# A change to a kernel

A Trainium2 kernel in raw Bass. Each change is traced through the code before it is run; then its result is given, and at the end why.

## The inputs

From the reference program:

~~~python
D_MODEL = 1024
BATCH = 1
SEQ = 128
DEPTH = 4
DEC_BATCH = 1
DEC_SEQ = 256
PAST_LEN = 128
GRID_W = 64
N_MIXERS = 4
N_LAYERS_POOL = (DEPTH + 3) // 4
N_LAYERS_SSD = (DEPTH + 2) // 4
N_LAYERS_CONV = (DEPTH + 1) // 4
N_LAYERS_ATTN = DEPTH // 4
N_MOD = 6
EPS = 1e-6
POOL_WINDOWS = (2, 4, 8, 16)
POOL_GROUP = D_MODEL // len(POOL_WINDOWS)
SSD_D_INNER = 2 * D_MODEL
SSD_HEAD_DIM = 64
SSD_HEADS = SSD_D_INNER // SSD_HEAD_DIM
SSD_GROUPS = 8
SSD_STATE = 128
SSD_CONV = 3
SSD_CHUNK = 128
SSD_GN = SSD_GROUPS * SSD_STATE
SSD_CONV_DIM = SSD_D_INNER + 2 * SSD_GN
SSD_IN_DIM = SSD_D_INNER + SSD_CONV_DIM + 2 * SSD_HEADS
CONF_KERNEL = 31
ATTN_HEADS = 8
ATTN_KV_HEADS = 2
ATTN_HEAD_DIM = 128
ROPE_THETA = 10000.0
Q_BLOCK = 128
FFN_DIM = 2816
FFN_CONV = 3
kernel_name = 'hybrid_diffusion_prefix_trunk_step'
~~~

The reference program's inputs, by name, type and shape:

~~~text
x_prompt: float32 [1, 128, 1024]
x_sample: float32 [1, 256, 1024]
state_ssd: float32 [1, 1, 2, 32, 64, 128]
cache_k: float32 [1, 1, 128, 2, 128]
cache_v: float32 [1, 1, 128, 2, 128]
c: float32 [1, 1024]
c_ctx: float32 [1024]
w_mod: float32 [4, 1024, 6144]
b_mod: float32 [4, 6144]
norm_g: float32 [4, 4, 1024]
pool_w: float32 [1, 4, 256, 256]
pool_scale: float32 [1, 1024]
ssd_w_in: float32 [1, 1024, 6208]
ssd_conv_w: float32 [1, 3, 4096]
ssd_conv_b: float32 [1, 4096]
ssd_dt_bias: float32 [1, 2, 32]
ssd_a_log: float32 [1, 2, 32]
ssd_d: float32 [1, 2, 32]
ssd_norm_g: float32 [1, 2048]
ssd_w_out: float32 [1, 2048, 1024]
conf_w_in: float32 [1, 1024, 2048]
conf_b_in: float32 [1, 2048]
conf_dw: float32 [1, 31, 1024]
conf_dw_b: float32 [1, 1024]
conf_ln_g: float32 [1, 1024]
conf_ln_b: float32 [1, 1024]
conf_w_out: float32 [1, 1024, 1024]
conf_b_out: float32 [1, 1024]
attn_w_qkv: float32 [1, 1024, 1536]
attn_q_g: float32 [1, 128]
attn_k_g: float32 [1, 128]
attn_w_o: float32 [1, 1024, 1024]
ffn_w_in: float32 [4, 1024, 5632]
ffn_dw: float32 [4, 3, 5632]
ffn_dw_b: float32 [4, 5632]
ffn_w_out: float32 [4, 2816, 1024]
~~~

## The kernel

This version passes the check below. Parts that the changes do not touch are left out, as marked.

~~~python
from contextlib import ExitStack
import numpy as np
import concourse.bass as bass
from concourse import mybir
F32 = mybir.dt.float32
F32R = mybir.dt.float32r
BF16 = mybir.dt.bfloat16
ALU = mybir.AluOpType
ACT = mybir.ActivationFunctionType
AX = mybir.AxisListType
P = 128
D = 1024
KD = D // P
CTX, LAT = 128, 256
LAT0 = CTX + 1
COLS = CTX + 1 + LAT + 1
AT = [0, LAT0, LAT0 + P]
# ... lines 18 to 27 left out
INNER = 2048
SSD_HEADS, HEAD = 32, 64
GROUPS, STATE = 8, 128
HPG = SSD_HEADS // GROUPS
GW = HPG * HEAD
KI = INNER // P
CONV_TILES = KI + 2 * GROUPS
NDT = 2 * SSD_HEADS
SCAN_LAG = 3
SCAN_SLOTS = SCAN_LAG + 1
C_SLOTS = 3
# ... lines 39 to 63 left out
AH, AKV, AD = 8, 2, 128
REP = AH // AKV
PAST = 128
# ... lines 67 to 71 left out
A_COS, A_SIN, A_PERM, A_G, A_V, A_ALL = 0, LAT, 2 * LAT, 2 * LAT + AD, 2 * LAT + AD + 2, 2 * LAT + AD + 2 + AKV * AD
# ... lines 73 to 88 left out
MOD_BYTES = 8 * D
# ... lines 90 to 93 left out
def plan():
    order = [Linear("pool", 2)]
    for l in range(DEPTH):
        if l == 1:
            order += [Linear("ssd_conv", CONV_TILES), Linear("ssd_dt", 1, KD * NDT), Linear("ssd_z", KI),
                      Linear("ssd_out", KI)]
# ... lines 100 to 116 left out
def mod_plan():
# ... lines 118 to 122 left out
    slot, uses, before, last, count = [], [], [], {}, {}
    for n, vectors in enumerate(phases):
        for i in range(MOD_PIECES * len(vectors)):
            if n == 0 or n == 1 and i < MOD_PIECES:
                s = len(slot) % START_SLOTS
# ... lines 128 to 130 left out
            slot.append(s)
            uses.append(count[s])
            before.append(last.get(s))
            last[s] = len(slot) - 1
    return phases, slot, uses, before
def build_trunk(nc, a, out):
    lin, order, owner, dve_at = plan()
    phases, mod_slot, mod_uses, mod_before = mod_plan()
    chunks = len(owner)
    with ExitStack() as ctx:
        def sb(name, shape, dt=F32, stack=ctx):
            return stack.enter_context(nc.sbuf_tensor(name, shape, dt))
# ... lines 143 to 148 stand in the diff
        h_lo = sb("h_lo", [P, KD, COLS], F32R)
        wk = sb("wk", [P, 2, D])
        stage = sb("stage", [P, 2, KD, P])
        raw = sb("raw", [P, SLOTS, WIDE])
# ... lines 153 to 163 stand in the diff
        tri = sb("tri", [P, 2, P])
        modc = sb("modc", [P, 2, 6, 2, KD])
        coef = sb("coef", [P, 2, 4, 2, KD])
        gains = sb("gains", [P, DEPTH, 4, KD])
        b_mod = sb("b_mod", [P, DEPTH, 6, KD])
# ... lines 169 to 172 left out
        dt_rows = sb("dt_rows", [P, 2, NDT])
        ssd_cols = sb("ssd_cols", [P, 3, KI])
# ... lines 175 to 182 left out
        with ExitStack() as part:
# ... lines 184 to 187 left out
        with ExitStack() as part:
            pool_m = sb("pool_m", [P, len(WINDOWS), POOL_W], F32, part)
            h_rows = sb("h_rows", [P, 3, D], F32, part)
            mod_more = sb("mod_more", [P, START_SLOTS - 2, 2 * D], F32, part)
        with ExitStack() as part:
            mod_base = sb("mod_base", [P, MOD_SLOTS - 2, 2 * D], F32, part)
        with ExitStack() as part:
            sb("g_under", [P, KF, 2, COLS], F32, part)
            mod_acc = sb("mod_acc", [P, 2 * D], F32, part)
        with ExitStack() as part:
            mod_y = []
            for i, count in enumerate((2, 3, 2)):
                with ExitStack() as under:
                    m = sb(f"mod_y{i}", [P, count, 2 * D], F32, under)
                mod_y += [(m, k) for k in range(count)]
                sb(f"mod_y_under{i}", [P, KI, COLS], F32, part)
        with ExitStack() as part:
            zt = sb("zt", [P, KI, COLS], F32, part)
            xbc = sb("xbc", [P, CONV_TILES, COLS], F32, part)
            state0 = sb("state0", [P, 2, 2, GW], F32, part)
            dtv = sb("dtv", [P, 3, NDT], F32, part)
            shift = sb("shift", [P, 3, NDT], F32, part)
            ident_r = sb("ident_r", [P, P], F32R, part)
            outside = sb("outside", [P, 2, P], F32R, part)
        with ExitStack() as part:
            y_hi = sb("y_hi", [P, KI, COLS], F32R, part)
            sb("y_between", [P, KI, COLS], F32, part)
            y_lo = sb("y_lo", [P, KI, COLS], F32R, part)
        with ExitStack() as part:
# ... lines 217 to 224 left out
        with ExitStack() as part:
            attn_tab = sb("attn_tab", [P, A_ALL], F32, part)
            qkv = sb("qkv", [P, QK, COLS], F32, part)
            q_turned = sb("q_turned", [P, AH, LAT], F32, part)
            k_all = sb("k_all", [P, AKV, PAST + LAT], F32, part)
            v_rows = sb("v_rows", [P, 3, AKV * AD], F32, part)
            rot_sin = sb("rot_sin", [P, 2, LAT], F32, part)
# ... lines 232 to 234 left out
            prob = sb("prob", [P, 2, PAST + LAT], F32, part)
            prob_t = sb("prob_t", [P, 2, PAST + LAT], F32, part)
            row_max = sb("row_max", [P, 2], F32, part)
            neg_max = sb("neg_max", [P, 2], F32, part)
            row_sum = sb("row_sum", [P, 2], F32, part)
            inv_sum = sb("inv_sum", [P, 2], F32, part)
        glu_dram = nc.dram_tensor("glu_dram", [CONV_PE, P, GLU_W], F32, kind="Internal").ap()
# ... lines 242 to 255 stand in the diff
        pooled_v = [flat_stage[:, k * 512:k * 512 + COLS] for k in range(2)]
        x_end = by_dir(flat_wk[:, 1536:2048])
        state_new = by_dir(flat_stage[:, 0:512])
        to_end = flat_stage[:, 512:704].rearrange("p (c h) -> p c h", c=3)
        full_decay = flat_stage[:, 704:896].rearrange("p (c h) -> p c h", c=3)
        state1 = [[under_h_lo[:, 2 * k + d, AT[1]:AT[1] + GW] for d in range(2)] for k in range(2)]
        dt_columns = flat_stage[0:NDT, 1408:1408 + COLS]
        ssd_sq = flat_wk[:, 0:4 * COLS].rearrange("p (s n) -> p s n", s=4)
        ssd_sum = flat_stage[:, 0:COLS]
        ln_sq = flat_wk[:, 0:4 * CONVOLVED].rearrange("p (s n) -> p s n", s=4)
        ln_std = flat_stage[:, 0:CONVOLVED]
        ln_inv = flat_stage[:, 512:512 + CONVOLVED]
        pair = [ctx.enter_context(nc.psum_tensor(f"pair{i}", [P, 1024], F32)) for i in range(4)]
# ... lines 269 to 338 left out
        dt_act = sem("dt_act")
        xbc_ready = sem("xbc_ready")
        s_turned = sem("s_turned")
        s_copied = sem("s_copied")
        s_cum = sem("s_cum")
# ... lines 344 to 349 stand in the diff
        s_cs = sem("s_cs")
        s_state = sem("s_state")
        s_taken = sem("s_taken")
        s_y = sem("s_y")
        s_out = sem("s_out")
# ... lines 355 to 410 left out
        EVAC_CONF = KI + 1
# ... lines 412 to 442 left out
        def seg_bank(u, d):
            return bank((2, 3, 7)[(2 * u + d) % 3])
# ... lines 445 to 474 left out
        class Chain:
            def __init__(self, engine, semaphore):
                self.engine, self.sem, self.n = engine, semaphore, 0
            def did(self, ins):
                ins.then_inc(self.sem, 1)
                self.n += 1
                return self.n
            def wait(self, n=None):
                self.engine.wait_ge(self.sem, self.n if n is None else n)
        @block.sync
        def _(sp):
# ... lines 486 to 501 left out
            def load_gate(t):
                sp.wait_ge(weighed, event(t, 0))
                sp.wait_ge(row_stored[t % 2], 16 * (t // 2 + 1))
                sp.dma_start(gb[:, :, :].rearrange("p s n -> p (s n)"),
                             rows_dram[t:1 + t, :].broadcast_to([P, 2 * D])).then_inc(gb_loaded, 16)
# ... lines 507 to 518 left out
            sp.dma_start(rowc[:, :], a["pool_scale"].broadcast_to([P, D])).then_inc(pool_scale_loaded, 16)
# ... lines 520 to 522 left out
            for to, name in ((taps, "taps"), (ssd_taps, "ssd_taps"), (dt_rows, "dt_rows"), (ssd_cols, "ssd_cols")):
                sp.dma_start(to[tuple(slice(None) for _ in to.shape)], a[name]).then_inc(tables_loaded, 16)
# ... lines 525 to 531 left out
            def scan_traffic():
# ... lines 533 to 544 left out
                sp.wait_ge(s_taken, 3 * (GROUPS - 1) + 1)
                sp.dma_start(out["state"][:, :, (GROUPS - 1) * GW:], state_new).then_inc(state_stored, 16)
                sp.wait_ge(state_stored, 16 * GROUPS)
                sp.wait_ge(s_out, 3 * GROUPS)
            def g_read(i):
                return (MOD_BYTES * (i + 1) - 1) // (8 * COLS)
            for n, s in enumerate(order[1:], 1):
# ... lines 552 to 582 left out
                elif s.name == "ssd_out":
# ... lines 584 to 591 left out
                    sp.wait_ge(y_lo_ready, KI)
# ... lines 593 to 597 left out
                elif s.name == "conf_in":
                    load_to(s.n0 + 10)
                    load_gate(4)
                    sp.dma_start(rowc[:, :], a["conf_out_b"].broadcast_to([P, D])).then_inc(rowc_loaded, 16)
# ... lines 602 to 641 left out
        def _(pool):
# ... lines 643 to 676 left out
            def scan_pool():
                for g, c, u, v in steps():
                    pool.wait_ge(s_copied, u + 1)
                    xt = turned[u % SCAN_SLOTS][:, P:P + GW].rearrange("p (h q) -> p h q", h=HPG)
                    if u:
                        pool.wait_ge(s_state, u)
                    for d in state_dirs(c):
                        h0 = d * SSD_HEADS + g * HPG
                        ins = pool.tensor_tensor(x_end[:, d, :].rearrange("p (h q) -> p h q", h=HPG), xt,
                                                 to_end[:, c, h0:h0 + HPG].unsqueeze(2).broadcast_to([P, HPG, HEAD]),
                                                 ALU.mult)
                    ins.then_inc(s_xend, 1)
                    if c:
                        for d in range(2):
                            pool.wait_ge(s_cexp, 2 * v + d + 1)
                            cs = c_scaled[v % C_SLOTS][:, d, :].rearrange("p (h i) -> p h i", h=HPG)
                            c0 = AT[c]
                            pool.tensor_tensor(cs, cs, xbc[:, KI + GROUPS + g, c0:c0 + P].unsqueeze(1).broadcast_to(
                                [P, HPG, P]), ALU.mult).then_inc(s_cs, 1)
            def ssd_end():
                n0 = lin["ssd_out"].n0
                for m in range(KI):
                    low_to(n0 + SLOTS + max(0, m - 6) // 2)
                    pool.wait_ge(y_sq_ready, m + 1)
                    if m == 1:
                        pool.wait_ge(state_stored, 16 * GROUPS)
                        pool.tensor_tensor(ssd_sum, ssd_sq[:, 0, :], ssd_sq[:, 1, :], ALU.add).then_inc(y_sq_added, 1)
                    elif m:
                        pool.wait_ge(y_sq_added, m - 1)
                        pool.tensor_tensor(ssd_sum, ssd_sum, ssd_sq[:, m % 4, :], ALU.add).then_inc(y_sq_added, 1)
                low_to(n0 + KI)
            def conf_pool():
# ... lines 709 to 716 left out
                for m in range(KD):
                    low_to(n0 + 2 * m + 5)
                    pool.wait_ge(evac, EVAC_CONF + 2 * m + 2)
                    for c0, w, k in STREAMS:
                        pool.tensor_tensor(glu[:, m, CGAP_AT[k]:CGAP_AT[k] + w], linear_half[:, m % HALF_SLOTS, c0:c0 + w],
                                           gate_half[:, m % HALF_SLOTS, c0:c0 + w], ALU.mult).then_inc(glu_ready, 1)
                    low_to(n0 + 2 * m + 6)
            def rope_pool():
                n0 = lin["qk"].n0
                pool.wait_ge(attn_loaded, 32)
                for i, t in enumerate(QK_ORDER):
                    low_to(n0 + i + 5)
                    pool.wait_ge(qk_normed, i + 1)
                    to = q_turned[:, t, :] if t < AH else k_all[:, t - AH, PAST:]
                    pool.tensor_tensor(to, qkv[:, t, LAT0:LAT0 + LAT], attn_tab[:, A_COS:A_COS + LAT],
# ... lines 732 to 753 left out
        def _(act):
# ... lines 755 to 867 left out
            def ssd_conv():
                s = lin["ssd_conv"]
                for j in range(CONV_TILES):
                    act.wait_ge(w_used, s.n0 + j + 1)
                    act.activation(xbc[:, j, :], tile_bank(j)[:, 0:COLS], ACT.Identity, scale=ssd_taps[:, j, 1:2],
# ... lines 873 to 876 left out
                    if j:
                        act.wait_ge(conv_done, s.conv0 + j)
                        act.activation(xbc[:, j - 1, :], xbc[:, j - 1, :], ACT.Silu).then_inc(xbc_ready, 1)
                act.wait_ge(conv_done, s.conv0 + CONV_TILES)
                act.activation(xbc[:, CONV_TILES - 1, :], xbc[:, CONV_TILES - 1, :], ACT.Silu).then_inc(xbc_ready, 1)
# ... lines 882 to 886 left out
            def dt_prepare():
                act.activation(rowc[:, 960:1024], dt_rows[:, 1, :], ACT.Exp).then_inc(dt_act, 1)
                act.wait_ge(w_used, lin["ssd_dt"].n0 + 1)
                act.activation(dt_columns, bank(7)[0:NDT, 0:COLS], ACT.Copy).then_inc(evac, 1)
# ... lines 891 to 893 left out
                act.activation(rowc[:, 576:768], rowc[:, 384:576], ACT.Exp, scale=-1.0).then_inc(dt_act, 1)
                for m in range(1, KI):
# ... lines 896 to 899 left out
                    if m == 6:
                        act.wait_ge(z_dt, DT_DVE - 1)
                        act.activation(to_end, to_end, ACT.Exp).then_inc(dt_act, 1)
                        act.activation(full_decay, full_decay, ACT.Exp).then_inc(dt_act, 1)
                        act.wait_ge(dt_pe, 3)
                        act.activation(cum_rows[:, :, :], bank(4)[:, 0:3 * P].rearrange("p (c i) -> p c i", c=3),
                                       ACT.Copy).then_inc(dt_act, 1)
            def scan_act():
                for g, c, u, v in steps():
                    if c:
                        if v >= C_SLOTS:
                            act.wait_ge(s_y, latent_step(v - C_SLOTS) + 1)
                        for d in range(2):
                            act.wait_ge(s_cum, 2 * u + d + 1)
                            act.activation(c_scaled[v % C_SLOTS][:, d, :], seg_bank(u, d), ACT.Exp).then_inc(s_cexp, 1)
                    for d in range(2):
                        act.wait_ge(s_seg, 2 * u + d + 1)
                        if u >= SCAN_SLOTS:
                            act.wait_ge(s_y, u - SCAN_SLOTS + 1)
                        to = decay[u % SCAN_SLOTS][:, d, :]
                        for h in range(HPG):
                            hs = slice(h * P, (h + 1) * P)
                            col = d * SSD_HEADS + g * HPG + h
                            ins = act.activation(to[:, hs], seg_bank(u, d)[:, hs], ACT.Exp, bias=shift[:, c, col:col + 1])
                        ins.then_inc(s_exp, 1)
            def ssd_end():
                n0 = lin["ssd_out"].n0
                for m in range(KI):
# ... lines 928 to 930 left out
                    act.activation(ssd_sq[:, m % 4, :], xbc[:, m, :], ACT.Square).then_inc(y_sq_ready, 1)
                    act.activation(y_hi[:, m, :], xbc[:, m, :], ACT.Identity, scale=ssd_cols[:, 2, m:m + 1]
                                   ).then_inc(y_hi_ready, 1)
                    round_to(n0 + SLOTS + max(0, m - 6) // 2)
                round_to(n0 + KI)
# ... lines 936 to 938 left out
            def conf_mix():
# ... lines 940 to 953 left out
                for m in range(2 * KD):
                    if m and conv_behind(m - 1) is not None:
# ... lines 956 to 983 left out
                act.activation(ln_std, bank(7)[:, 0:CONVOLVED], ACT.Sqrt, scale=1.0 / D,
# ... lines 985 to 1073 left out
            act.dma_start(gb[:, :, :].rearrange("p s n -> p (s n)"),
                          rows_dram[0:1, :].broadcast_to([P, 2 * D])).then_inc(gb_loaded, 16)
# ... lines 1076 to 1110 left out
        def _(vec):
            ch = Chain(vec, dve)
# ... lines 1113 to 1124 left out
            def mod_vector(i):
# ... lines 1126 to 1132 left out
                vec.tensor_tensor(modc[:, l % 2, v, :, :], mod_turned[:, i % 2, :, 0:2].rearrange("p t s -> p s t"),
                                  b_mod[:, l, v, :].unsqueeze(1).broadcast_to([P, 2, KD]), ALU.add).then_inc(mod_done, 1)
            def coefficient(l, part):
# ... lines 1136 to 1138 left out
                if part % 2 == 0:
                    vec.scalar_tensor_tensor(out=coef[:, l % 2, part, :, :], in0=modc[:, l % 2, v, :, :], scalar=1.0,
                                             in1=gain, op0=ALU.add, op1=ALU.mult).then_inc(coef_ready, 1)
# ... lines 1142 to 1159 left out
            def weigh(t, c):
                e, s = event(t, c), STREAM[c]
                to = wk[:, e % 2, :]
# ... lines 1163 to 1166 left out
                if t in (0, 4):
                    vec.wait_ge(rowc_loaded if t else pool_scale_loaded, 16)
                    vec.tensor_tensor(to, src, rowc[:, :], ALU.add if t else ALU.mult).then_inc(pre_ready, 1)
# ... lines 1170 to 1173 left out
                vec.tensor_tensor(to, src, gb[:, s, :], ALU.mult).then_inc(weighed, 1)
            def residual(t, c):
                e, i = event(t, c), squares(t, c, 0)
                invert(i)
                if t == 2:
                    ch.did(vec.tensor_tensor(inv[:, i:i + 1], inv[:, i:i + 1], ssd_inv[:, c:c + 1], ALU.mult))
                    ch.wait()
                vec.wait_ge(weighed, e + 1)
                vec.scalar_tensor_tensor(out=x[:, c, :], in0=wk[:, e % 2, :], scalar=inv[:, i:i + 1], in1=x[:, c, :],
                                         op0=ALU.mult, op1=ALU.add).then_inc(x_ready, 1)
# ... lines 1184 to 1251 left out
            def ffn_in(l):
                s = lin[f"ffn_in{l}"]
                p0 = l * PAIRS
                for j in range(FFN_TILES):
# ... lines 1256 to 1258 left out
                    vec.scalar_tensor_tensor(out=acc[:, j % 4, 1:COLS], in0=b[:, 0:COLS - 1], scalar=taps[:, l, j, 0:1],
                                             in1=acc[:, j % 4, 1:COLS], op0=ALU.mult, op1=ALU.add).then_inc(tap_first, 1)
# ... lines 1261 to 1265 left out
                    vec.scalar_tensor_tensor(out=acc[:, j % 4, 0:COLS - 1], in0=b[:, 1:COLS], scalar=taps[:, l, j, 2:3],
                                             in1=acc[:, j % 4, 0:COLS - 1], op0=ALU.mult, op1=ALU.add).then_inc(conv_done, 1)
# ... lines 1268 to 1281 left out
            def ssd_conv():
                s = lin["ssd_conv"]
                for j in range(CONV_TILES):
# ... lines 1285 to 1287 left out
                    vec.scalar_tensor_tensor(out=xbc[:, j, 1:COLS], in0=b[:, 0:COLS - 1], scalar=ssd_taps[:, j, 0:1],
                                             in1=xbc[:, j, 1:COLS], op0=ALU.mult, op1=ALU.add).then_inc(tap_first, 1)
                    vec.wait_ge(tap_first, c + 1)
                    vec.scalar_tensor_tensor(out=xbc[:, j, 0:COLS - 1], in0=b[:, 1:COLS], scalar=ssd_taps[:, j, 2:3],
                                             in1=xbc[:, j, 0:COLS - 1], op0=ALU.mult, op1=ALU.add).then_inc(conv_done, 1)
                    low_to(s.n0 + j + 5)
                low_to(lin["ssd_z"].n0 + 4)
            def dt_prepare():
# ... lines 1296 to 1300 left out
                r, v, mag, e, q = (rowc[:, j * 192:(j + 1) * 192] for j in range(5))
                v3 = v.rearrange("p (c h) -> p c h", c=3)
                vec.wait_ge(dt_pe, 1)
                link(vec.tensor_tensor(v3, bank(6)[:, 0:192].rearrange("p (c h) -> p c h", c=3),
                                       dt_rows[:, 0, :].unsqueeze(1).broadcast_to([P, 3, NDT]), ALU.add))
# ... lines 1306 to 1308 left out
                link(vec.tensor_scalar(r, e, 2.0, None, ALU.add))
# ... lines 1310 to 1313 left out
                for k in (13, 11, 9, 7, 5, 3):
                    link(vec.scalar_tensor_tensor(out=q, in0=q, scalar=1.0 / k, in1=mag, op0=ALU.add, op1=ALU.mult))
                link(vec.scalar_tensor_tensor(out=q, in0=q, scalar=1.0, in1=r, op0=ALU.add, op1=ALU.mult))
                link(vec.tensor_scalar(v, v, 0.0, None, ALU.max))
                flat_dt = dtv[:, :, :].rearrange("p c h -> p (c h)")
                link(vec.scalar_tensor_tensor(out=flat_dt, in0=q, scalar=2.0, in1=v, op0=ALU.mult, op1=ALU.add))
                link(vec.scalar_tensor_tensor(out=adt, in0=rowc[:, 960:1024].unsqueeze(1).broadcast_to([P, 3, NDT]),
                                              scalar=-1.0, in1=dtv[:, :, :], op0=ALU.mult, op1=ALU.mult))
                assert n[0] == DT_ADT
                link(vec.tensor_scalar(log_dt, flat_dt, DT_LEAST, None, ALU.max))
# ... lines 1324 to 1330 stand in the diff
                cum = bank(5)[:, 0:192].rearrange("p (c h) -> p c h", c=3)
                total = bank(5)[:, 192:384].rearrange("p (c h) -> p c h", c=3)
                vec.wait_ge(dt_act, 3)
                ch.did(vec.tensor_copy(full_decay, total))
                ch.did(vec.scalar_tensor_tensor(out=shift[:, :, :], in0=cum, scalar=-1.0,
                                                in1=log_dt.rearrange("p (c h) -> p c h", c=3), op0=ALU.mult, op1=ALU.add))
                ch.wait()
                link(vec.tensor_tensor(to_end, full_decay, cum, ALU.subtract))
                low_to(lin["ssd_z"].n0 + 10)
                vec.wait_ge(dt_act, 6)
                link(vec.tensor_tensor(to_end, to_end, dtv[:, :, :], ALU.mult))
                for d in range(2):
# ... lines 1343 to 1348 stand in the diff
                skip = ssd_cols[:, 0, :]
                ch.did(vec.tensor_tensor(skip, skip, ssd_cols[:, 1, :], ALU.add))
                ch.wait()
                def output(g, c, u):
                    vec.wait_ge(s_y, u + 1)
                    c0 = AT[c]
                    for t in range(2):
                        k = 2 * g + t
                        ins = vec.scalar_tensor_tensor(
                            out=xbc[:, k, c0:c0 + P], in0=xbc[:, k, c0:c0 + P], scalar=skip[:, k:k + 1],
                            in1=bank(4 + u % 2)[:, t * P:(t + 1) * P], op0=ALU.mult, op1=ALU.add)
                        if t:
                            ins.then_inc(s_out, 1)
                        else:
                            ch.did(ins)
                def take_state(g, c, u):
# ... lines 1365 to 1371 left out
                    h0 = d * SSD_HEADS + g * HPG
# ... lines 1373 to 1376 left out
                    n = ch.did(vec.tensor_tensor(
                        state1[g % 2][d].rearrange("p (h q) -> p h q", h=HPG),
                        state0[:, g % 2, d, :].rearrange("p (h q) -> p h q", h=HPG),
                        full_decay[:, c, h0:h0 + HPG].unsqueeze(2).broadcast_to([P, HPG, HEAD]), ALU.mult))
                    ch.wait(n)
                    vec.tensor_tensor(state1[g % 2][d], state1[g % 2][d], bank(6)[:, d * GW:(d + 1) * GW],
                                      ALU.add).then_inc(s_taken, 1)
                for g, c, u, v in steps():
# ... lines 1385 to 1387 left out
                    vec.tensor_copy(turned[u % SCAN_SLOTS][:, 0:P + GW], bank(u % 2)[:, 0:P + GW]).then_inc(s_copied, 1)
                    if u:
                        take_state(*ALL_STEPS[u - 1][:3])
                    for d in range(2):
                        vec.wait_ge(s_exp, 2 * u + d + 1)
                        w = decay[u % SCAN_SLOTS][:, d, :].rearrange("p (h i) -> p h i", h=HPG)
                        vec.tensor_tensor(w, w, bank(u % 2)[:, P + GW:].unsqueeze(1).broadcast_to([P, HPG, P]),
# ... lines 1395 to 1400 left out
            def ssd_end():
                n0 = lin["ssd_out"].n0
                vec.wait_ge(s_out, 3 * GROUPS)
                vec.wait_ge(s_y, 3 * GROUPS)
                def y_low(m):
                    vec.wait_ge(y_hi_ready, m + 1)
                    vec.scalar_tensor_tensor(out=y_lo[:, m, :], in0=xbc[:, m, :], scalar=ssd_cols[:, 2, m:m + 1],
                                             in1=y_hi[:, m, :].bitcast(F32), op0=ALU.mult, op1=ALU.subtract
                                             ).then_inc(y_lo_ready, 1)
                for m in range(KI):
                    vec.tensor_tensor(xbc[:, m, :], xbc[:, m, :], zt[:, m, :], ALU.mult).then_inc(yz_ready, 1)
# ... lines 1412 to 1418 left out
            def conf_mix():
                vec.wait_ge(conf_loaded, 16)
                ch.did(vec.tensor_tensor(ident4[:, :], ident[:, 0:LANES], ident[:, LANES:2 * LANES], ALU.add))
                for q in range(2, QUARTER):
                    ch.wait()
                    ch.did(vec.tensor_tensor(ident4[:, :], ident4[:, :], ident[:, q * LANES:(q + 1) * LANES], ALU.add))
                ch.wait()
# ... lines 1426 to 1433 left out
                for group in CONV_GROUPS:
                    size = len(group)
                    base = group[0] * TAPS31
                    for m in group:
# ... lines 1438 to 1440 left out
                        vec.tensor_scalar(tap_bank(m), glu[:, m, 0:CONVOLVED], conf_tab[:, m * TAPS31:m * TAPS31 + 1],
                                          conf_tab[:, C_DWB + m:C_DWB + m + 1], ALU.mult, ALU.add).then_inc(conf_tap, 1)
                    for k in range(1, TAPS31):
                        for m in group:
                            vec.wait_ge(conf_tap, base + size * (k - 1) + m - group[0] + 1)
                            vec.scalar_tensor_tensor(
                                out=tap_bank(m), in0=glu[:, m, k:k + CONVOLVED],
                                scalar=conf_tab[:, m * TAPS31 + k:m * TAPS31 + k + 1],
                                in1=tap_bank(m), op0=ALU.mult, op1=ALU.add).then_inc(conf_tap, 1)
                vec.wait_ge(ln_sum, 1)
                for m in range(KD):
                    vec.scalar_tensor_tensor(out=convolved[:, m, :], in0=bank(6)[:, 0:CONVOLVED], scalar=-1.0 / D,
                                             in1=convolved[:, m, :], op0=ALU.mult, op1=ALU.add).then_inc(ln_centred, 1)
# ... lines 1454 to 1470 left out
            def qk_mix():
                n0 = lin["qk"].n0
                vec.wait_ge(attn_loaded, 32)
                def rotate(i):
# ... lines 1475 to 1480 left out
                    to = q_turned[:, t, :] if t < AH else k_all[:, t - AH, PAST:]
                    vec.wait_ge(qk_cos, i + 1)
                    vec.wait_ge(qk_sin, i + 1)
                    vec.tensor_tensor(to, to, rot_sin[:, i % 2, :], ALU.add).then_inc(qk_turned, 1)
# ... lines 1485 to 1548 left out
            ch.wait()
# ... lines 1550 to 1596 left out
        def _(ten):
# ... lines 1598 to 1600 left out
            def mod_piece(p):
# ... lines 1602 to 1606 left out
                to = mod_bank(i)
                for k in range(2):
                    for q in range(4):
                        ins = ten.matmul(to[32 * q:32 * q + 32, :], cond32[:, 2 * j + k, :], w[:, k, :, q, :],
                                         start=j == 0 and k == 0, stop=j == MOD_PIECES - 1 and k == 1,
                                         skip_group_check=True)
# ... lines 1613 to 1659 left out
            def out_part(hi, lo, k, n, c, first, last):
                cols = slice(AT[c], AT[c] + P)
                for half in range(2):
                    to = bank(2 * c + half)
# ... lines 1664 to 1725 left out
            def dt_prepare():
                dt = lin["ssd_dt"]
                chunk_ready(dt.n0)
                tile(bank(7)[0:NDT, 0:COLS], dt.n0, NDT, slice(0, COLS)).then_inc(w_used, 1)
                z_tiles(0, 1)
                ten.wait_ge(evac, EVAC_DT + 1)
                for c in range(3):
                    ins = ten.transpose(bank(6)[:, c * NDT:(c + 1) * NDT], dt_columns[:, AT[c]:AT[c] + P],
                                        ident[0:NDT, 0:NDT])
# ... lines 1735 to 1738 left out
                for d in range(2):
                    hs = slice(d * SSD_HEADS, (d + 1) * SSD_HEADS)
                    ten.matmul(cum[:, :, hs], tri[:, d, :], adt[:, :, hs], start=True, stop=True, skip_group_check=True)
                ten.matmul(bank(5)[:, 192:384], ones[:, :], adt.rearrange("p c h -> p (c h)"),
                           start=True, stop=True, skip_group_check=True).then_inc(dt_pe, 1)
                for c in range(3):
                    for d in range(2):
                        hs = slice(d * SSD_HEADS, (d + 1) * SSD_HEADS)
                        for rows in range(2 * d, 2 * d + 2):
                            ins = ten.matmul(bank(4)[rows * SSD_HEADS:(rows + 1) * SSD_HEADS, c * P:(c + 1) * P],
                                             adt[:, c, hs], tri[:, d, :], start=True, stop=True, skip_group_check=True)
                ins.then_inc(dt_pe, 1)
                z_tiles(4, KI)
                ten.wait_ge(evac, EVAC_Z + KI)
            def scan_pe():
                def output(g, c, u, v, heads):
                    if heads[0] == 0:
# ... lines 1756 to 1759 left out
                        if c:
                            ten.wait_ge(s_cs, 2 * v + 2)
# ... lines 1762 to 1765 left out
                    for first in heads[::2]:
                        for n in range(last + 1):
                            for h in (first, first + 1):
                                o = b[HEAD * (h % 2):HEAD * (h % 2 + 1), h // 2 * P:(h // 2 + 1) * P]
                                hs, ws, d = slice(h * HEAD, (h + 1) * HEAD), slice(h * P, (h + 1) * P), n % 2
                                if n < 2:
                                    lhs = turned[u % SCAN_SLOTS][:, P + h * HEAD:P + (h + 1) * HEAD]
                                    rhs = decay[u % SCAN_SLOTS][:, d, ws]
                                else:
                                    lhs = state0[:, g % 2, d, hs] if d == c - 1 else state1[g % 2][d][:, hs]
                                    rhs = c_scaled[v % C_SLOTS][:, d, ws]
                                ins = ten.matmul(o, lhs, rhs, start=n == 0, stop=n == last)
                    if heads[-1] == HPG - 1:
                        ins.then_inc(s_y, 1)
                def outside_of(u, d):
                    ten.matmul(seg_bank(u, d), ident_r[:, :], outside[:, d, :].unsqueeze(1).broadcast_to([P, HPG, P]),
                               start=False, stop=True, skip_group_check=True).then_inc(s_seg, 1)
                def states(c, u):
                    ten.wait_ge(s_copied, u + 1)
                    ten.wait_ge(s_xend, u + 1)
                    if u:
                        ten.wait_ge(s_taken, u)
                    for d in state_dirs(c):
                        ins = ten.matmul(bank(6)[:, d * GW:(d + 1) * GW], turned[u % SCAN_SLOTS][:, 0:P], x_end[:, d, :],
# ... lines 1790 to 1796 stand in the diff
                        ten.wait_ge(s_copied, u - 1)
                        ten.wait_ge(s_w, 2 * (u - 1))
                    b = bank(u % 2)
                    cols = slice(c0, c0 + P)
                    ten.transpose(b[:, 0:P], xbc[:, KI + g, cols], ident[:, :])
                    for t in range(2):
                        ten.transpose(b[:, (t + 1) * P:(t + 2) * P], xbc[:, 2 * g + t, cols], ident[:, :])
                    ten.matmul(b[:, 3 * P:], xbc[:, KI + g, cols], xbc[:, KI + GROUPS + g, cols],
                               start=True, stop=True).then_inc(s_turned, 1)
                    if u:
                        states((u - 1) % 3, u - 1)
                    for d in range(2):
# ... lines 1809 to 1819 stand in the diff
                        if u >= SCAN_LAG:
                            output(*ALL_STEPS[u - SCAN_LAG], range(2 * d, 2 * d + 2))
                        if c:
                            ten.wait_ge(s_cexp, 2 * v + d + 1)
                            outside_of(u, d)
                states(2, 3 * GROUPS - 1)
                for step in ALL_STEPS[-SCAN_LAG:]:
                    output(*step, range(HPG))
            def ssd():
# ... lines 1829 to 1837 left out
                def ready(k):
                    ten.wait_ge(y_lo_ready, k + 1)
                    if k == KI - TAIL:
                        ten.wait_ge(y_sq_added, KI - 1)
                        for c in range(3):
                            ins = ten.matmul(bank(6)[:, c:c + 1], ssd_sum[:, AT[c]:AT[c] + P], ones[:, 0:1], start=True,
                                             stop=True, skip_group_check=True)
                        ins.then_inc(y_sum, 1)
                def free(c):
                    ten.wait_ge(s_out, 3 * GROUPS)
                    ten.wait_ge(s_taken, 3 * GROUPS)
                    ten.wait_ge(s_w, 6 * GROUPS)
                out_product(sums, 2, y_hi, y_lo, ready, free)
            def conf():
                s = lin["conf_in"]
                in_start(3)
                def conv(k):
# ... lines 1855 to 1859 left out
                    for t in range(TAP_GROUPS):
                        for q in range(QUARTER):
                            ins = ten.matmul(b[q * LANES:(q + 1) * LANES, 0:CONVOLVED], tap_diag[:, k, q, t, :],
                                             shifted[:, k % SHIFT_SLOTS, q, QUARTER * t:QUARTER * t + CONVOLVED],
                                             start=t == 0, stop=t == TAP_GROUPS - 1, skip_group_check=True)
# ... lines 1865 to 1872 left out
                for j in range(2 * KD):
# ... lines 1874 to 1876 left out
                    if conv_behind(j) is not None:
# ... lines 1878 to 1897 left out
            def attn():
# ... lines 1899 to 1905 left out
                def rotated(i):
# ... lines 1907 to 1909 left out
                    ten.matmul(rot_bank(i), attn_tab[:, A_PERM:A_PERM + AD],
                               qkv[:, QK_ORDER[i], LAT0:LAT0 + LAT], start=True, stop=True).then_inc(qk_rot, 1)
# ... lines 1912 to 1962 left out
                def values(h, c, u):
# ... lines 1964 to 1967 left out
                    if c:
                        rows = [attn_tab[:, A_V + kv.start:A_V + kv.stop], v_rows[:, 1, kv], v_rows[:, 2, kv]]
                    else:
                        rows = [v_rows[:, 0, kv]]
# ... lines 1972 to 1996 left out
            def pool_mix():
# ... lines 1998 to 2000 left out
                for g in range(len(WINDOWS)):
                    to = bank((0, 1, 2, 4)[g])
# ... lines 2003 to 2009 left out
                for k in range(KD):
# ... lines 2011 to 2013 left out
                    ten.matmul(bank(6 + k % 2)[:, 0:LAT0], h_rows[:, 0, ks], pool_m[:, g, 0:LAT0], start=True, stop=True,
                               skip_group_check=True)
# ... lines 2016 to 2030 left out
                for c in range(3):
# ... lines 2032 to 2037 left out
                    for g in range(4):
                        to = pair[c][:, g * 256:(g + 1) * 256]
# ... lines 2040 to 2163 left out
~~~

## The check

Each version is built for the chip and then run in the instruction-level simulator with its race detector on. The run must end, and the outputs must be finite and agree with the reference within bounds. A version can fail by a data race, a semaphore race, a deadlock, NaN or inf, wrong values, a read of memory that it has not written, or a refusal by the build. The simulator fills memory that was never written with NaN and refuses most reads of bytes that still belong to an earlier tile. The race detector takes semaphore waits and drains, with what follows from them, as order. Queue order serves between TensorE's matmuls and transposes, except in the row-tile case below; on another engine it does not order a compute instruction's write after an earlier compute instruction's read, whatever the distance. It also counts as data races, when nothing orders them, two engines on one PSUM bank and 32-partition quadrant, reads included; two matmuls from different row tiles of one tiling mode into one bank and quadrant; and two Pool instructions in which different Q7 cores both read or both write the same 16 partitions, the cores being counted from each operand's start partition. A wait on an engine's compute instruction covers its earlier compute instructions. Most reads of SBUF or PSUM bytes last written under another tensor's name are refused, padding included.

## Change 1, to the kernel above

~~~diff
--- before.py
+++ after.py
@@ -143,6 +143,8 @@
         def sem(name):
             return ctx.enter_context(nc.semaphore(name))
         x = sb("x", [P, 3, D])
+        with ExitStack() as part:
+            under_h_hi = sb("under_h_hi", [P, KD * COLS], F32, part)
         h_hi = sb("h_hi", [P, KD, COLS], F32R)
         with ExitStack() as part:
             under_h_lo = sb("under_h_lo", [P, KD, COLS], F32, part)
@@ -153,11 +155,16 @@
         w_hi = sb("w_hi", [P, SLOTS, WIDE], F32R)
         w_lo = sb("w_lo", [P, SLOTS, WIDE], F32R)
         mod_raw = sb("mod_raw", [P, 2, 2 * D])
+        with ExitStack() as part:
+            cum_sel = sb("cum_sel", [P, 3, HPG, P], F32R, part)
         gb = sb("gb", [P, 2, D])
         rowc = sb("rowc", [P, D])
         with ExitStack() as part:
             cum_rows = sb("cum_rows", [P, 3, P], F32R, part)
-            head_row = sb("head_row", [P, NDT], F32R, part)
+            head_row = sb("head_row", [P, NDT], F32, part)
+            group_row = sb("group_row", [P, 2 * GROUPS], F32R, part)
+            group_col = sb("group_col", [P, 2 * GROUPS], F32, part)
+            head_col = sb("head_col", [P, HPG], F32, part)
         junk = sb("junk", [P, D], BF16)
         ident = sb("ident", [P, P])
         ones = sb("ones", [P, P])
@@ -242,14 +249,13 @@
         rows_dram = nc.dram_tensor("rows_dram", [2 * DEPTH, 16 * P], F32, kind="Internal").ap()
         g_hi, g_lo = g[:, :, 0, :], g[:, :, 1, :]
         flat_mod = mod_raw[:, :, :].rearrange("p s n -> p (s n)")
-        flat_gb = gb[:, :, :].rearrange("p s n -> p (s n)")
         flat_wk = wk[:, :, :].rearrange("p s n -> p (s n)")
         flat_stage = stage[:, :, :, :].rearrange("p s k n -> p (s k n)")
         def by_dir(ap):
             return ap.rearrange("p (d n) -> p d n", d=2)
         decay = [by_dir(flat_mod[:, k * 1024:(k + 1) * 1024]) for k in range(SCAN_SLOTS)]
-        c_scaled = [by_dir(flat_gb[:, 1024:2048]), by_dir(flat_wk[:, 512:1536]), by_dir(rowc[:, :])]
-        turned = [flat_gb[:, 0:512], flat_gb[:, 512:1024], flat_wk[:, 0:512], flat_stage[:, 1408:1920]]
+        c_scaled = [by_dir(under_h_hi[:, 1024:2048]), by_dir(flat_wk[:, 512:1536]), by_dir(rowc[:, :])]
+        turned = [under_h_hi[:, 0:512], under_h_hi[:, 512:1024], flat_wk[:, 0:512], flat_stage[:, 1408:1920]]
         adt = flat_wk[:, 512:704].rearrange("p (c h) -> p c h", c=3)
         log_dt = flat_wk[:, 704:896]
         pool_sums = flat_wk[:, 0:len(WINDOWS) * COLS].rearrange("p (g n) -> p g n", g=len(WINDOWS))
@@ -344,6 +350,7 @@
         s_cexp = sem("s_cexp")
         s_seg = sem("s_seg")
         s_rows = sem("s_rows")
+        s_selected = sem("s_selected")
         s_exp = sem("s_exp")
         s_w = sem("s_w")
         s_xend = sem("s_xend")
@@ -1324,7 +1331,12 @@
                 halves = ident[:, :].rearrange("p (d r h) -> p d r h", d=2, r=2)
                 ch.did(vec.tensor_tensor(head_row[:, :].rearrange("p (d h) -> p d h", d=2), halves[:, :, 0, :],
                                          halves[:, :, 1, :], ALU.add))
+                ch.wait()
+                ch.did(vec.tensor_reduce(group_col[:, :], head_row[:, :].rearrange("p (g h) -> p g h", h=HPG), AX.X, ALU.add))
+                ch.did(vec.tensor_reduce(head_col[:, :], head_row[:, :].rearrange("p (g h) -> p h g", h=HPG), AX.X, ALU.add))
                 ch.did(vec.tensor_copy(ident_r[:, :], ident[:, :]))
+                ch.wait()
+                ch.did(vec.tensor_copy(group_row[:, :], group_col[:, :]))
                 ch.did(vec.tensor_scalar(outside[:, :, :], tri[:, :, :], 1.0, FAR, ALU.subtract, ALU.mult))
                 low_to(lin["ssd_z"].n0 + 6)
                 vec.wait_ge(dt_pe, 2)
@@ -1343,6 +1355,10 @@
                     low_rows = slice((2 * d + 1) * SSD_HEADS, (2 * d + 2) * SSD_HEADS)
                     vec.tensor_tensor(cum_rows[low_rows, :, :], bank(4)[low_rows, 0:3 * P].rearrange("p (c i) -> p c i", c=3),
                                       cum_rows[low_rows, :, :].bitcast(F32), ALU.subtract).then_inc(s_rows, 1)
+                vec.wait_ge(s_rows, 2)
+                for h in range(HPG):
+                    vec.tensor_scalar(cum_sel[:, :, h, :], cum_rows[:, :, :].bitcast(F32), head_col[:, h:h + 1], None,
+                                      ALU.mult).then_inc(s_selected, 1)
                 low_to(lin["ssd_out"].n0 + SLOTS)
                 assert n[0] == DT_DVE
             def scan_dve():
@@ -1790,7 +1806,7 @@
                                          start=True, stop=True, skip_group_check=True)
                     ins.then_inc(s_state, 1)
                 ten.wait_ge(xbc_ready, CONV_TILES)
-                ten.wait_ge(s_rows, 2)
+                ten.wait_ge(s_selected, HPG)
                 for g, c, u, v in steps():
                     c0 = AT[c]
                     if u >= 2:
@@ -1809,11 +1825,10 @@
                         i = 2 * u + d - 3
                         if i >= 0:
                             ten.wait_ge(s_exp, i + 1)
-                        for h in range(HPG):
-                            col = d * SSD_HEADS + g * HPG + h
-                            ins = ten.matmul(seg_bank(u, d)[:, h * P:(h + 1) * P], head_row[:, col:col + 1].broadcast_to([P, P]),
-                                             cum_rows[:, c, :], start=h == 0, stop=False, skip_group_check=True)
-                        ins.then_inc(s_cum, 1)
+                        col = d * GROUPS + g
+                        ten.matmul(seg_bank(u, d), group_row[:, col:col + 1].broadcast_to([P, P]),
+                                   cum_sel[:, c, :, :].rearrange("p h i -> p (h i)"), start=True, stop=False,
+                                   skip_group_check=True).then_inc(s_cum, 1)
                         if not c:
                             outside_of(u, d)
                     for d in range(2):
~~~

### Trace

1. The diff, hunk by hunk.
 - `under_h_hi`, `[P, KD * COLS]` F32, is opened and closed just before `h_hi`.
 - `cum_sel`, `[P, 3, HPG, P]` F32R, is opened and closed just before `gb`. In the `part` ahead of `junk`, `head_row` becomes F32, and `group_row`, `group_col` and `head_col` join it.
 - `c_scaled[0]` and `turned[0:2]` move from `flat_gb` to `under_h_hi`; `flat_gb` goes.
 - Semaphore `s_selected` is new.
 - VectorE `dt_prepare` gains two `tensor_reduce`, a copy into `group_row` and two `ch.wait()`.
 - VectorE gains `wait_ge(s_rows, 2)` and four `tensor_scalar` into `cum_sel`.
 - `scan_pe` waits on `s_selected` in place of `s_rows`.
 - Four matmuls per (u, d) become one of 512 columns into `seg_bank(u, d)`.

2. Sizes. `under_h_hi` is 8 * 386 * 4 = 12352 bytes, the same as `h_hi`. `cum_sel` is 3 * 4 * 128 * 4 = 6144 bytes, below the 8192 of `gb`. The `junk` part holds 1536 + 256 + 64 + 64 + 16 = 1936 bytes, below 2048. SBUF does not grow under 32-byte rounding.

3. Is the arithmetic the same? Column `d*32 + g*4 + h` of `head_row` has a one in partitions `d*64 + g*4 + h` and 32 above it (hi and lo rows). With `(g h)`, h = 4, the first reduce sums four neighbours, so `group_col[:, d*8 + g]` marks the eight rows of that direction and group. The second sums over 16 groups, so `head_col[:, h]` marks rows whose index is h modulo 4.
 First trip, g = 0, d = 0, h = 0: the group marks partitions 0-3 and 32-35, and block 0 of `cum_sel` keeps 0 and 32 of those. Middle, g = 4, d = 1, h = 2: the group marks 80-83 and 112-115, and the block keeps 82 and 114. Last, g = 7, d = 1, h = 3: 95 and 127. These are the rows that the old `head_row` column selected. Multiplying by 1 or 0 leaves the split values as they were.

4. Is the wide matmul legal? The output is 512 fp32, exactly one 2 KiB bank. The Trainium skill's PSUM page says that a first matmul clears the bits of the whole bank in the quadrants it writes. `start=True` on this one and `start=False` in `outside_of` therefore add as before. Both operands are F32R, written as F32R by `tensor_scalar` and `tensor_copy`. The reduces write F32.

5. Are the new VectorE chains ordered? `head_row` is followed by `ch.wait()`, then both reduces and the `ident_r` copy, then `ch.wait()`, then the read of `group_col`. `head_col` is read after that wait too. The `cum_rows` low rows raise `s_rows` to 2, and VectorE waits for 2 before reading all 128 partitions. `s_selected` reaches 4, and TensorE waits for `HPG` = 4. A wait on that engine covers its earlier writes of `group_row`, `ident_r` and `outside`. This closes.

6. Is `gb` free while `cum_sel` holds its bytes? The last earlier readers are the `weigh` instructions of VectorE, and each `residual` waits `weighed` at e + 1. The lines placing the next `load_gate` are left out. `scan_traffic` waits `s_out` at 24, which follows the last `s_y` and thereby every earlier TensorE read of `cum_sel`. The load that follows fills all 2 * D columns under the name `gb`. No fault shows here.

7. Is `h_hi` idle while the scan writes `under_h_hi`? VectorE copies into `turned[0]` behind the transposes and the matmul that raises `s_turned`. Those come after `z_tiles(4, KI)` on TensorE, whose matmuls complete in order. The activations' own values in `h_hi` are finished with by then, so nothing races on entry.

8. What of the bytes that must survive? `h_hi` is `[P, KD, COLS]` with COLS = 386 = 128 + 1 + 256 + 1. Token columns start at `AT` = 0, 129 and 257. Columns 128 and 385 of every k are gaps: no token has them.
 They matter, because the convolutions take neighbours across them. `ffn_in` reads `b[:, 0:COLS - 1]` and `b[:, 1:COLS]`, so the bank must hold all 386 columns, gaps included, and gap inputs must be zero for the edges to be zero. `ssd_conv` likewise activates `tile_bank(j)[:, 0:COLS]`.

9. Which flat elements does the change write? `turned[0]` covers 0-511, `turned[1]` 512-1023, and `c_scaled[0]` 1024-2047. In `h_hi`, k = 0 has its gaps at flat 128 and 385; k = 1 at 514 and 771; k = 2 at 900 and 1157; k = 3 at 1286 and 1543; k = 4 at 1672 and 1929. `turned[u % 4][:, 0:P + GW]` at u = 0 writes flat 0-383, covering 128. At u = 1 it writes 512-895, covering 514 and 771. `c_scaled[0]` is written whole at v = 0, covering 1157, 1286, 1543, 1672 and 1929. So at least eight gap columns now hold scan data, written under the name `under_h_hi`.

10. Did the neighbouring overlay face the same matter? `state1` takes `under_h_lo[:, 2 * k + d, AT[1]:AT[1] + GW]`, columns 129 to 384 of four k. That is exactly the span between the two gaps, and it leaves 128 and 385 alone. The new overlay is flat and does not step around them.

11. Does anything rewrite the gaps before the next read? No hunk adds a fill of `h_hi` after the scan. The printed addressing places tokens by `AT[c]` and width P, which never reaches 128 or 385. The lines that write `h_hi` are left out, so a rewrite per layer cannot be excluded outright. The shape of `state1` speaks for gaps that are filled once and kept. The next reader is the input product of layer 1's `ffn_in`, whose moving operand spans the gap columns. There the bytes were last written under `under_h_hi`, and the check refuses such a read, padding included.

12. Remaining places. `junk` is next written after the scan, downstream of VectorE and TensorE waits that cover the readers of `group_row` and `head_col`. The removed `s_rows` wait of TensorE is implied by `s_selected`. In `seg_bank`, the `s_exp` wait before reuse is unchanged. Nothing here fails.

13. Weighing. The selection arithmetic, the chains and the bank use hold. The overlay on `h_hi` destroys the gap columns, and the first feed-forward product after the scan reads them on every schedule. The forecast is a refused read of bytes still belonging to `under_h_hi`. Were it not refused, stale scan values in the gaps would spoil the convolution edges.

Verdict before the run: it reads memory that it has not written, or goes out of bounds (chance of passing: 11 in 100).

### Result

The version read memory that it had not written, or went out of bounds.

~~~text
RuntimeError: Attempt to read data for sbuf tensor h_hi (id: 8) accessed memory that's potentially conflicting with
  - under_h_hi (line 142, 
~~~

## Trying a fix

Steps 9 to 11 found this fault. The message's `h_hi` (id 8) is the tensor read, `under_h_hi` the last writer; it is cut after line 142. The nine gap columns at flat 128 to 1929 need zeros under `h_hi` again, written after the scan's last `s_y`.

~~~diff
--- before.py
+++ after.py
@@ -1419,4 +1419,6 @@
                 vec.wait_ge(s_out, 3 * GROUPS)
                 vec.wait_ge(s_y, 3 * GROUPS)
+                for gap in (CTX, COLS - 1):
+                    ch.did(vec.tensor_scalar(h_hi[:, :, gap:gap + 1], ident[:, 0:KD].unsqueeze(2), 0.0, None, ALU.mult))
                 def y_low(m):
                     vec.wait_ge(y_hi_ready, m + 1)
~~~

The last `s_y` covers TensorE's reads and, through its waits, the reads and writes of the other engines. VectorE then writes F32R zeros into both gaps of all eight k, and its later `x_ready` should order them before the next product. No space is added and `ch` counts its own increments. The risks are a left-out reader before `ssd_end`, or a second fault hidden by the first; both look small. Chance of passing: 85 in 100.

The patched version passed the check.

The run confirms that zeros written under `h_hi` before the next product satisfy the check; the patched version was not run on a chip. The patch cures the fault and keeps the whole change, at the price of two more VectorE instructions. The try's "nine gap columns" is wrong: the scan writes eight. That `x_ready` orders the fill before the readers rested on left-out lines. Scratch placed between the gaps, as `state1` is, would be another way, but that span is 256 columns wide, so the 384 of `turned` and the 512 per direction of `c_scaled` would have to be split.

## Why change 1 failed

The rule is the check's own sentence on bytes "last written under another tensor's name", padding included. Before the change `turned[0]`, `turned[1]` and `c_scaled[0]` lay in `gb`, which has no gap columns and whose next load fills all of it, so the scan left the gaps of `h_hi` alone.

By the code a chip would be harmed too (not run): `b[:, 0:COLS - 1]` and `b[:, 1:COLS]` in `ffn_in` carry gap products into edge tokens.

The trace in hindsight. The forecast was right. Steps 8 and 9 decided it, and step 10 supported them with the `state1` span of 129 to 384. The recount of step 9 gives 1 + 2 + 5 = 8 gap elements: a copy 384 wide stops short of 385 and of 900.

Step 11 rested on left-out lines for whether anything refills the gaps. The failing run shows that some read of `h_hi` still met `under_h_hi` bytes, and the patched version passes once both gaps are refilled. That the reader is layer 1's `ffn_in` stays likely. The patched version also keeps the selection of step 3, the wide matmul of step 4 and the overlay of step 6, and its pass agrees with all three.

To carry over. When scratch is laid over a tensor whose rows hold padding columns that later reads include, map each flat range onto those columns and check whether they are rewritten under the tensor's own name before the next read.
